# A change to a kernel

A Trainium2 kernel in Tile. Each change is traced through the code before it is run; then its result is given, and at the end why.

## The inputs

From the reference program:

~~~python
D_MODEL = 1024
BATCH = 1
SEQ = 256
DEPTH = 1
MEM_LEN = 256
DA_HEADS = 4
DA_HEAD_DIM = 64
DA_V_DIM = 2 * DA_HEAD_DIM
DA_QK_WIDTH = DA_HEADS * 2 * DA_HEAD_DIM
DA_WIDTH = DA_HEADS * DA_V_DIM
RW_HEADS = 4
RW_HEAD_DIM = 64
RW_WIDTH = RW_HEADS * RW_HEAD_DIM
RW_DECAY_LORA = 64
RW_AAA_LORA = 64
RW_GATE_LORA = 128
RW_COLS = 3 * RW_WIDTH + RW_DECAY_LORA + RW_AAA_LORA + RW_GATE_LORA
MEM_HEADS = 4
MEM_HEAD_DIM = 64
MEM_WIDTH = MEM_HEADS * MEM_HEAD_DIM
D_MIX = DA_WIDTH + RW_WIDTH + MEM_WIDTH
D_IN = 2 * DA_QK_WIDTH + DA_WIDTH + RW_COLS + MEM_WIDTH
Q_BLOCK = 128
N_GROUPS = 4
EXPERTS_PER_GROUP = 4
N_EXPERTS = N_GROUPS * EXPERTS_PER_GROUP
TOP_K_IN_GROUP = 2
D_EXPERT = 512
RMS_EPS = 1e-6
RW_GN_EPS = 64e-5
MASK_VALUE = -1e30
DEPTH_2 = 2
HEAD_DIM = 64
N_HEADS = D_MODEL // HEAD_DIM
A_HEADS = N_HEADS // 2
A_BRANCHES = ((128, 1), (512, 4), (2048, 16))
B_HEADS = N_HEADS - A_HEADS
B_Q_RANK = D_MODEL // 4
IDX_HEADS = 8
IDX_DIM = 32
TOPK_MAX = 256
def setup_inputs(seed=0):
    out = dict(first_inputs(seed))
    for name, value in second_inputs(seed + 1).items():
        if name != "x":
            out[name + "_2"] = value
    return out
def setup_inputs(seed=0):
    import zlib
    import numpy as np
    out = dict(_drawn_inputs(seed))
    spreads = {}
    factors = {'da_lambda_q2': 2.722,
     'da_lambda_k2': 22.514,
     'rw_w2': 22.561,
     'rw_k_k': 23.313,
     'rw_k_a': 3.92,
     'rw_gn_w': 18.435,
     'rw_gn_b': 29.231,
     'mem_norm': 7.357,
     'mem_q_norm': 7.652,
     'mem_k_norm': 8.0,
     'b_group_router': 15.965,
     'b_expert_router': 30.75,
     'final_g_2': 23.823,
     'hyb_cq_g_2': 49.007,
     'swa_sinks_2': 11.321,
     'da_q_norm': 8.0,
     'da_k_norm': 5.717,
     'da_lambda_q1': 46.376,
     'da_lambda_k1': 64.0,
     'da_subln': 6.274,
     'ffn_norm': 6.031,
     'norm_g_2': 2.695,
     'rel_bias_table_2': 3.867}
    for name, (base, spread) in spreads.items():
        noise = np.random.default_rng([zlib.crc32(name.encode()), seed]).standard_normal(out[name].shape)
        drawn = base * np.exp(spread * noise) if base else spread * noise
        out[name] = jnp.asarray(drawn.astype(out[name].dtype))
    for name, factor in factors.items():
        out[name] = (out[name] * factor).astype(out[name].dtype)
    return out
~~~

## The kernel

This version passes the check below. Parts that the changes do not touch are left out, as marked.

~~~python
import itertools
import math
from contextlib import ExitStack, contextmanager
import numpy as np
import concourse.bacc as _bacc
import concourse.bass as bass
import concourse.tile as _tile
from concourse import mybir
from concourse.bass_utils import run_bass_kernel_spmd as _run
F32 = mybir.dt.float32
F32R = mybir.dt.float32r
BF16 = mybir.dt.bfloat16
I32 = mybir.dt.int32
AF = mybir.ActivationFunctionType
OP = mybir.AluOpType
AX = mybir.AxisListType
PSUM = bass.MemoryType.PSUM
DRAM = bass.MemoryType.DRAM
# ... lines 19 to 24 stand in the diff
        nc = self.nc
        self.const = ctx.enter_context(tc.tile_pool(name="const", bufs=1))
        self.wk = ctx.enter_context(tc.tile_pool(name="wk", bufs=2))
        self.dram = ctx.enter_context(tc.tile_pool(name="dram", bufs=1, space=DRAM))
        self.raw0 = ctx.enter_context(tc.tile_pool(name="raw0", bufs=RAW))
        self.base = [self.raw0] * RAW
        self.wsp = ctx.enter_context(tc.tile_pool(name="wsp", bufs=NW))
        self.lend = ctx.enter_context(tc.tile_pool(name="lend", bufs=NV))
        self.ahead, self.nsc = [], 3
        self.n = 0
        self.setup()
    def nm(self, s):
        self.n += 1
        return f"{s}_{self.n}"
    @contextmanager
    def banks(self, **count):
        self.nbank = count
        with self.tc.tile_pool(name=self.nm("pp"), bufs=1, space=PSUM) as self.pp:
            yield
    def bank(self, tag):
        return self.pp.tile([128, 512], F32, name=self.nm(tag), tag=tag, bufs=self.nbank[tag])
    def acc(self):
        return self.bank("acc")
    def trp(self):
        return self.bank("tr")
    def rkb(self):
        return self.bank("rk")
    def setup(self):
        nc = self.nc
        self.ident = self.const.tile([128, 128], F32, name="ident")
# ... lines 55 to 65 left out
    def col(self, name, i=0, n=1):
        o = COLS[name][0]
        return self.cols[:, o + i:o + i + n]
    def load(self, src, pieces=1):
        if self.ahead:
            return self.ahead.pop(0)
        r = next(self.ring).tile([128, 4096], F32, name=self.nm("raw"), tag="raw")
        n = src.shape[-1] // pieces
        for i in range(0, src.shape[-1], n):
            self.nc.sync.dma_start(r[:, i:i + n], src[:, i:i + n])
        return r
    def split(self, x):
        nc = self.nc
        n = x.shape[-1]
        p = next(self.splits)
        hi, lo = (p.tile([128, 1024], F32, name=self.nm(z), tag=z).bitcast(F32R) for z in ("wh", "wl"))
        nc.scalar.copy(hi[:, :n], x)
        nc.vector.tensor_tensor(lo[:, :n], x, hi[:, :n].bitcast(F32), OP.subtract)
        return hi, lo
# ... lines 85 to 89 left out
    def rstd(self, ss, eps, out=None):
        r = self.wk.tile([128, ss.shape[-1]], F32, name=self.nm("rstd"), tag="rstd", bufs=8) if out is None else out
        self.nc.gpsimd.tensor_scalar(r, ss, eps, None, OP.add)
        self.nc.gpsimd.tensor_tensor(r, r, self.mhalf.to_broadcast(list(r.shape)), OP.pow)
# ... lines 94 to 99 left out
    def prep(self, h, gain, into=None):
# ... lines 101 to 103 left out
        def fill(t):
            for a in range(2):
# ... lines 106 to 113 left out
                g = self.col(gain, a * 4, 4)
                nc.vector.tensor_tensor(xf, p3, g.unsqueeze(2).to_broadcast([128, 4, 128]), OP.mult)
                nc.scalar.copy(dh, xf)
# ... lines 117 to 119 left out
    def proj2(self, w, ncol, xh, xl, first):
# ... lines 121 to 123 left out
        parts = [self.split(w[:, i * 1024:(i + 1) * 1024]) for i in range(8 * ncol // 1024)]
        def one(t, k):
            hi, lo = parts[k // kk]
# ... lines 127 to 139 left out
    def weights(self, extra, nsplit):
        with ExitStack() as st:
            pools = list(self.base)
            if extra:
                pools += [st.enter_context(self.tc.tile_pool(name=self.nm("raw"), bufs=extra))] * extra
# ... lines 145 to 155 left out
    def ffn(self, h, idx, x, follow):
# ... lines 157 to 160 left out
        wsrc = self.I[f"ffn{idx}"]
        for j in range(6):
            n = 512 if j < 5 else 256
            if j < 5:
                wg = self.load(wsrc[2 * j])
                g = self.proj2(wg, 512, xh, xl, j == 0)
                wu = self.load(wsrc[2 * j + 1])
                u = self.proj2(wu, 512, xh, xl, j == 0)
            else:
                wgu = self.load(wsrc[10])
                g = self.proj2(wgu[:, :2048], 256, xh, xl, False)
                u = self.proj2(wgu[:, 2048:], 256, xh, xl, False)
            for t in range(2):
# ... lines 174 to 182 left out
                nc.scalar.copy(dh, p3)
                nc.vector.tensor_sub(hl[:, 4 * j:4 * j + n // 128, t * 128:(t + 1) * 128], p3, dh.bitcast(F32))
        src = [wsrc[11 + b][:, :(4 if b < 5 else 2) * 1024] for b in range(6)]
        x, after = follow()
        list(self.project_back(src, hh, hl, h, range(22), TAIL[idx], after, scale=0.5))
        return x
    def bias_vectors(self):
        nc = self.nc
        oh = self.sb([1024], "bias_const")[:32, :2 * BL + 32]
        nc.scalar.dma_start(oh, self.I["bconst"])
        ps = self.trp()
        nc.tensor.matmul(ps[:32, :BL], oh[:, 2 * BL:], oh[:, :BL], start=True, stop=True)
        rows = oh[:, BL:2 * BL]
        nc.vector.tensor_add(rows, ps[:32, :BL], rows)
        self.bvec = self.dram.tile([32, BL], F32, name="bvec")
        nc.scalar.dma_start(self.bvec, rows)
    def load_bias(self, h0):
        b = self.ph.tile([128, 4, T], F32, name=self.nm("bias"), tag="bias", bufs=2)
        v = self.bvec
        src = bass.AP(v.tensor, v.offset + h0 * BL, [[1, 128], [BL, 4], [1, T]])
        self.nc.scalar.dma_start(b, src)
        return b
    def row_bc(self, cols):
# ... lines 206 to 210 left out
        nc.scalar.copy(bc, ps[:, :T])
        return bc
    def by_k(self, w, n, nk=8):
        kk = 1024 // n
        ps = [self.split(w[:, k * n:min(k + kk, nk) * n]) for k in range(0, nk, kk)]
# ... lines 216 to 220 left out
    def by_col(self, w, c, nk=8):
        hi, lo = self.split(w[:, c * nk * 128:(c + 1) * nk * 128])
# ... lines 223 to 237 left out
    def attn_scores(self, qT, kT, biases, sink=None, raw=False):
        nc, wk = self.nc, self.ph
        out, dens = [], []
        for e in range(2):
            r = slice(64 * e, 64 * e + 64)
            ps = self.acc()
            nc.tensor.matmul(ps[:, 0:128], qT[r, 0:128], kT[r, 0:128], start=True, stop=True)
            nc.tensor.matmul(ps[:, 128:384], qT[r, 128:256], kT[r, :], start=True, stop=True)
            s = wk.tile([128, 384], F32, name=self.nm("sc"), tag="sc", bufs=self.nsc)
            nm = wk.tile([128, 2], F32, name=self.nm("nm"), tag="nm", bufs=4)
# ... lines 248 to 258 left out
            if not raw:
                for b, sl in ((0, slice(0, 128)), (1, slice(128, 384))):
                    nc.vector.tensor_scalar(s[:, sl], s[:, sl], den[:, b:b + 1], None, OP.mult)
            out.append(s)
            dens.append(den)
        return (out, dens) if raw else out
    def attn_out(self, s2, v, vcol, oh, ol, j):
        nc, wk = self.nc, self.ph
        po = self.acc()
        for e in range(2):
            r = slice(64 * e, 64 * e + 64)
            pt = self.trp()
            for i in range(3):
                nc.tensor.transpose(pt[:, i * 128:(i + 1) * 128], s2[e][:, i * 128:(i + 1) * 128], self.ident)
            pT = wk.tile([128, 384], F32, name=self.nm("pT"), tag="pT", bufs=2)
            nc.scalar.copy(pT, pt[:, :384])
            c = vcol[e]
            nc.tensor.matmul(po[r, :T], v[0][:, c:c + 64], pT[:, :T], start=True, stop=False)
            nc.tensor.matmul(po[r, 128:T], v[1][:, c:c + 64], pT[:, T:], start=False, stop=True)
        nc.scalar.copy(oh[:, j, :], po[:, :T])
        nc.vector.tensor_sub(ol[:, j, :], po[:, :T], oh[:, j, :].bitcast(F32))
    def staggered(self, n, first, second, then=()):
        kept = first(0)
        then = iter(then)
        for j in range(n):
            ahead = first(j + 1) if j + 1 < n else next(then, None)
            second(j, kept)
            kept = ahead
        for _ in then:
            pass
    def project_back(self, wsrc, xh, xl, h, order, tail, after, scale=None, tags=("acc",) * 4):
        nc = self.nc
# ... lines 291 to 300 stand in the diff
            self.mm3(y[t][a], (xh[:, k, ts], xl[:, k, ts]), (parts[k][0][:, s], parts[k][1][:, s]), k == order[0],
                     k == order[-1])
        for k in order[:-tail]:
            for t in range(2):
                for a in range(2):
                    one(t, k, a)
        yield
        for t in range(2):
            for k in order[-tail:-1]:
                for a in range(2):
                    one(t, k, a)
            for a in range(2):
                one(t, order[-1], a)
                s = slice(a * 512, (a + 1) * 512)
                if scale is None:
                    nc.vector.tensor_add(h[t][:, s], y[t][a], h[t][:, s])
                else:
                    nc.vector.scalar_tensor_tensor(h[t][:, s], y[t][a], scale, h[t][:, s], OP.mult, OP.add)
            after(t)
    def o_tiles(self):
        return [self.ph.tile([128, 8, T], F32R, name=self.nm("o" + c), tag="o" + c, bufs=1) for c in "hl"]
    def evac_rows(self, ps, bc, scale, tag, bufs):
        x = self.ph.tile([128, T], F32, name=self.nm(tag), tag=tag, bufs=bufs)
        self.nc.vector.scalar_tensor_tensor(x, ps[:, :T], scale, bc, OP.mult, OP.mult)
        return x
    def head_bias(self, b, i):
        return b[:, i, 127::-1], b[:, i, ::-1]
    def swa(self, h, x, follow):
        W = self.I["swa"]
        xh, xl, rs = x
        kv = self.projN(self.by_k(self.load(self.I["swa_kv"]), 256), 0, 256, xh, xl, True)
        v = self.natural([ps[:, 128:] for ps in kv], self.pair(128, "vs0", "vs1"), rs)
        kT = [self.repeated_T([ps[:, 64 * g:64 * g + 64] for ps in kv], rs, "kT", 2) for g in range(2)]
        bc = self.row_bc(rs)
        oh, ol = self.o_tiles()
        raws, bias = {}, {}
        def first(j):
# ... lines 338 to 340 left out
            if c == 0:
                raws[g] = self.load(W[g])
            qT = self.evac_rows(self.projT(self.by_col(raws[g], c), xh, xl), bc, 0.125, "qT", 2)
            return self.attn_scores(qT, kT[g], [self.head_bias(bias[0], 2 * (j % 2) + e) for e in range(2)],
                                    self.col("sinks", 2 * j, 2))
        x, after = follow()
        self.staggered(8, first, lambda j, s2: self.attn_out(s2, v, [64 * (j // 4)] * 2, oh, ol, j),
                       self.project_back([W[2], W[3]], oh, ol, h, range(8), TAIL["swa"], after))
        return x
    def natural(self, ps, out, rs):
        for t in range(2):
            self.nc.scalar.activation(out[t], ps[t][:, :out[t].shape[-1]], AF.Copy, scale=rs[t])
        return out
    def repeated_T(self, ps, rs, tag, bufs):
        out = self.ph.tile([128, T], F32, name=self.nm(tag), tag=tag, bufs=bufs)
        pt = self.trp()
        n = ps[0].shape[-1]
# ... lines 358 to 366 left out
    def hyb(self, h, x, follow):
        nc, wk = self.nc, self.ph
        W = self.I["hyb"]
# ... lines 370 to 374 left out
        ps = self.projN(self.by_k(self.load(self.I["hyb_c"]), 296), 0, 296, xh, xl, True)
# ... lines 376 to 380 left out
        for t in range(2):
# ... lines 382 to 389 left out
            nc.vector.tensor_tensor(xf[:, :2], p3, self.col("cq_g", 0, 2).unsqueeze(2).to_broadcast([128, 2, 128]),
                                    OP.mult)
            ts = slice(t * 128, (t + 1) * 128)
            nc.scalar.copy(ch[:, :, ts], xf[:, :2])
            nc.vector.tensor_sub(cl[:, :, ts], xf[:, :2], ch[:, :, ts].bitcast(F32))
        v = {0: self.natural(self.projN(self.by_k(self.load(W[0]), 512), 0, 512, xh, xl),
# ... lines 396 to 399 left out
        def index():
            getq = self.by_k(self.load(self.I["hyb_q"]), 768, 2)
            qi = []
            for c in range(2):
                ps = self.projT(getq, ch, cl, 2, 512 + 128 * c)
                q = wk.tile([128, T], F32, name=self.nm("qi"), tag="qi", bufs=2)
                nc.scalar.copy(q, ps[:, :T])
                qi.append(q)
            for c in range(4):
                ps = self.projT(getq, ch, cl, 2, 128 * c)
                q = wk.tile([128, T], F32, name=self.nm("qb"), tag="qb", bufs=4)
                nc.scalar.activation(q, ps[:, :T], AF.Copy, scale=0.125)
                qb.append(q)
            score = None
            for hd in range(8):
                r = slice(32 * (hd % 4), 32 * (hd % 4) + 32)
                q = qi[hd // 4]
                ps = self.acc()
                nc.tensor.matmul(ps[:, 0:128], q[r, 0:128], kiT[r, 0:128], start=True, stop=True,
                                 tile_position=(32 * (hd % 4), 0))
                nc.tensor.matmul(ps[:, 128:384], q[r, 128:256], kiT[r, :], start=True, stop=True,
                                 tile_position=(32 * (hd % 4), 0))
                rl = wk.tile([128, 384], F32, name=self.nm("rl"), tag="sc", bufs=self.nsc)
                nc.scalar.activation(rl, ps[:, :384], AF.Relu)
                new = wk.tile([128, 384], F32, name=self.nm("score"), tag="score", bufs=3)
                for b, sl, cz in blocks:
                    nc.vector.scalar_tensor_tensor(new[:, sl], rl[:, sl], cw[b][:, 256 + hd:257 + hd],
                                                   cz if score is None else score[:, sl], OP.mult, OP.add)
                score = new
            for b, sl, _ in blocks:
                cur = score
                for it in range(8):
                    m8 = wk.tile([128, 8], F32, name=self.nm("m8"), tag="m8", bufs=2)
                    nc.vector.max(m8, cur[:, sl])
                    nxt = wk.tile([128, 384], F32, name=self.nm("rep"), tag="score", bufs=3)
                    nc.vector.match_replace(nxt[:, sl], m8, cur[:, sl], -3.0e38)
                    cur = nxt
                nc.vector.tensor_scalar(madd[:, sl], cur[:, sl], -2.0e38, -1.0e30, OP.is_gt, OP.mult)
        oh, ol = self.o_tiles()
        raws, bias = {}, {}
        def first(j):
            if j % 2 == 0:
                bias[0] = self.load_bias(2 * j)
            if j == 2:
                index()
            c = 2 * (j % 2)
            hb = [self.head_bias(bias[0], c + e) for e in range(2)]
            if j < 4:
                if j % 2 == 0:
                    raws[0] = self.load(W[1 + j // 2])
                qT = self.evac_rows(self.projT(self.by_col(raws[0], c), xh, xl), bc, 0.125, "qa", 2)
                kT = self.evac_rows(self.projT(self.by_col(raws[0], c + 1), xh, xl), bc, 1.0, "ka", 2)
                return self.attn_scores(qT, kT, hb)
            if j == 4:
                v[1] = self.natural(self.projN(self.by_k(self.load(W[3]), 512), 0, 512, xh, xl),
                                    self.pair(512, "ch", "cl"), rs)
                raws[0] = self.load(W[4])
            kT = self.evac_rows(self.projT(self.by_col(raws[0], j - 4), xh, xl), bc, 1.0, "ka", 2)
            bb = []
            for z in hb:
                t = wk.tile([128, 384], F32, name=self.nm("bb"), tag="bb", bufs=3)
                for (b, sl, _), zb in zip(blocks, z):
                    nc.gpsimd.tensor_tensor(t[:, sl], zb, madd[:, sl], OP.add)
                bb.append((t[:, :128], t[:, 128:]))
            return self.attn_scores(qb[j - 4], kT, bb)
        def second(j, s2):
            c = 128 * (j % 4)
            self.attn_out(s2, v[j // 4], [c, c + 64], oh, ol, j)
        x, after = follow()
        self.staggered(8, first, second,
                       self.project_back([W[5], W[6]], oh, ol, h, range(8), TAIL["hyb"], after))
        return x
    def mixers(self, x, more, follow):
        scratch, ph = ExitStack(), ExitStack()
        ph.enter_context(self.phase())
        self.rp = scratch.enter_context(self.tc.tile_pool(name="rp", bufs=2, side="right"))
        nc, wk = self.nc, self.ph
        self.c1 = self.rp.tile([128, NC1], F32, name="c1", tag="c1", bufs=1)
        self.cm = self.const.tile([128, NCM], F32, name="cm")
        (xh, xl, rs), fill = self.prep(x, "attn_g")
        fill(0)
        fill(1)
        bc = self.row_bc(rs)
        W = self.I["win"]
        nc.scalar.dma_start(self.cm, self.I["colsm"])
        half = lambda z: z.rearrange("p (k t) -> p k t", k=8).bitcast(F32R)
        def project(src, n, out, z=(xh, xl, rs)):
# ... lines 487 to 498 stand in the diff
            nc.sync.dma_start(mem[t], self.I["mem"][t * 128:(t + 1) * 128])
        m = next(self.ring).tile([128, 4096], F32, name="memT", tag="raw")
        xm, fill = self.prep(mem, "mem_g", (half(m[:, :2048]), half(m[:, 2048:])))
        fill(0)
# ... lines 503 to 522 stand in the diff
            for j in range(2):
                nc.tensor.transpose(ps[:, j * 128:j * 128 + 128], Y[:, 4 * t + 2 * j:4 * t + 2 * j + 2, :], self.ident)
            p3 = ps[:, :256].rearrange("p (j t) -> p j t", j=2)
            nc.scalar.copy(oh[:, 4:6, ts], p3)
# ... lines 527 to 532 stand in the diff
        pools = {"f": None, "w": self.wsp, "v": self.lend}
        for c, side in (("r", "right"), ("l", "left")):
            pools[c] = more.enter_context(self.tc.tile_pool(name=self.nm("half"), bufs=MOE_SLOTS.count(c), side=side))
        self.slots = [pools[c] for c in MOE_SLOTS]
        self.nsc = 4
        return logits
    def k1(self, name, i=0, n=None):
        o, w = COLS1[name]
        return self.c1[:, o + i:o + i + (w if n is None else n)]
    def sb(self, shape, tag, bufs=1, cls="a"):
        n = int(np.prod(shape))
        for size, count in CLASSES[cls]:
            if n <= size:
                pool = self.rp if cls == "r" else self.ph
                t = pool.tile([128, size], F32, name=self.nm(tag), tag=f"{cls}{size}", bufs=count)[:, :n]
                if len(shape) == 2:
                    return t.rearrange("p (a b) -> p a b", a=shape[0])
                if len(shape) == 3:
                    return t.rearrange("p (a b c) -> p a b c", a=shape[0], b=shape[1])
                return t
    def lent(self, tag):
        z = self.lend.tile([128, 1024], F32, name=self.nm("lent"), tag=tag)
        return [z[:, :512], z[:, 512:]]
    def rwkv_inputs(self, W, xh, xl, bc):
        nc = self.nc
        out = [self.sb([2, T], "mix", cls="r") for _ in range(4)]
        for n, i in enumerate(RW_ORDER):
            if n == 0:
                raw = self.load(W[0], 4)
                nc.sync.dma_start(self.c1, self.I["cols1"])
            elif n == 4:
                raw = self.load(W[1])
            ps = self.projT(self.by_col(raw, n % 4), xh, xl)
# ... lines 566 to 576 left out
    def rwkv(self, rw):
        nc = self.nc
        sb = lambda shape, tag, bufs=1: self.sb(shape, tag, cls="r")
# ... lines 580 to 585 left out
        half = sb([8], "half")
# ... lines 587 to 591 left out
        for src, bank, rows in ((zp, zp, slice(0, 64)), (ap, ap, slice(64, 128))):
# ... lines 593 to 597 left out
        (kk, a), (sg, invb), (sq, kn), (bo, N4) = self.lent("wh"), self.lent("wl"), two("sqkn"), two("boN4")
# ... lines 599 to 647 left out
        tiles = lambda z: [z[:, 0, :], z[:, 1, :]]
# ... lines 649 to 658 left out
        act.copy(bonus, bp[:, :8])
# ... lines 660 to 665 left out
        act.copy(g, gps.rearrange("p (i c) -> p i c", c=64))
# ... lines 667 to 671 left out
        (NN, N0T), (N2, N2T) = ([c8(z) for z in self.lent(tag)] for tag in ("wh", "wl"))
        XT, X = (sb([8, 64], z) for z in ("XT", "X"))
        hs = [slice(0, 4), slice(4, 8)]
        of = [(par, hp, e, slice(64 * par, 64 * par + 64), slice(64 * e, 64 * e + 64))
              for hp in range(2) for e in range(2) for par in range(2)]
        ck = lambda t, par: slice((2 * t + par) * 64, (2 * t + par) * 64 + 64)
        def against_kr(t, src, dst, banks):
            p3 = [b.rearrange("p (i t) -> p i t", i=4) for b in banks]
            for par, hp, e, cp, es in of:
                mm(p3[e][cp, 2 * t + hp, :], src[hp][es, ck(t, par)], KR[hp][es, :, ck(t, par)], start=True, stop=True)
            for e in range(2):
                vec.tensor_tensor(dst[:, 4 * t + e:4 * t + 4:2, :], p3[e][:, 2 * t:2 * t + 2, :], maskkr, OP.mult)
        def natural(src, dst, t, bank):
            for hp in range(2):
                s = (KR[hp][:, 0, t * 128:t * 128 + 128] if src is None else src[hp][:, t * 128:t * 128 + 128])
                o = (2 * t + hp) * 128
                tr(bank[:, o:o + 128], s, self.ident)
            act.copy(dst[:, hs[t], 0:64], bank[:, t * 256:t * 256 + 256].rearrange("p (i c) -> p i c", i=4))
# ... lines 690 to 710 left out
        for t in range(2):
            s = hs[t]
            act.copy(N2[:, s, :], chunks(t, b2, N0T, NN))
# ... lines 714 to 719 left out
        for t in range(2):
            s = hs[t]
            act.copy(N4[:, s, :], chunks(t, b4, N2T, N2))
# ... lines 723 to 733 left out
        for name, src in (("off16", v), ("off32", None), ("off64", nbT)):
            QT, G = (c8(z) for z in self.lent("wh"))
            bg, bx, bxt = self.rkb(), None if name == "off64" else self.rkb(), self.rkb()
            for t in range(2):
                s = hs[t]
                pool.tensor_tensor(QT[:, s, :], NT[:, s, :], m64(name), OP.mult)
                act.copy(G[:, s, :], chunks(t, bg, QT, X))
# ... lines 741 to 755 left out
            for t in range(2):
                natural(src, dst, t, bank)
            if name == "off32":
                bank = self.rkb()
                for t in range(2):
                    act.copy(KC[:, hs[t], 64:], chunks(t, bank, CR[:, :, 0:64], Vn))
# ... lines 762 to 768 left out
        for t in range(2):
# ... lines 770 to 774 left out
            act.copy(Z[:, hs[t], :], p3)
# ... lines 776 to 830 left out
        py, pe = self.rkb(), [self.rkb(), self.rkb()]
        for t in range(2):
# ... lines 833 to 839 left out
            act.copy(Y[:, s, :], p3)
# ... lines 841 to 870 left out
    def heads_T(self, xs, nj, gain, scale, tag):
        nc = self.nc
        out = self.sb([nj, T], tag, 1)
        for t in range(2):
            self.head_norm(xs[t], 2 * nj, xs[t])
            ps = self.trp()
            for j in range(nj):
                nc.tensor.transpose(ps[:, j * 128:j * 128 + 128], xs[t][:, j * 128:j * 128 + 128], self.ident)
            nc.vector.tensor_scalar(out[:, :, t * 128:t * 128 + 128],
                                    ps[:, :nj * 128].rearrange("p (j t) -> p j t", j=nj), gain, scale,
                                    OP.mult, OP.mult)
        return out
    def diff_consts(self):
        nc, sb = self.nc, self.sb
        pos = sb([2 + T], "pos").bitcast(I32)
        nc.scalar.dma_start(pos, self.I["pos"])
        lam = sb([256], "lam")
        nc.scalar.dma_start(lam, self.I["lam"])
        dist = sb([384], "dist")
        for b, sl, n in ((0, slice(0, 128), 128), (1, slice(128, 384), 256)):
            nc.vector.tensor_tensor(dist[:, sl], pos[:, b:b + 1].to_broadcast([128, n]), pos[:, 2:2 + n], OP.subtract)
            nc.gpsimd.affine_select(dist[:, sl], dist[:, sl], pattern=[[-1, n]], compare_op=OP.is_ge, fill=1.0e33,
                                    base=128 * b, channel_multiplier=1)
        ls = sb([2], "ls")
        lj = sb([64], "lj")
        for i in range(2):
            nc.vector.tensor_tensor_reduce(lj, lam[:, 128 * i:128 * i + 64], lam[:, 128 * i + 64:128 * i + 128], 1.0, 0.0,
                                           OP.mult, OP.add, ls[:, i:i + 1])
        nc.scalar.activation(ls, ls, AF.Exp)
        nlam = sb([1], "nlam")
        nc.vector.tensor_tensor(nlam, ls[:, 1:2], ls[:, 0:1], OP.subtract)
        nc.vector.tensor_scalar(nlam, nlam, -(0.8 - 0.6 * math.exp(0.0)), None, OP.add)
        return dist, nlam
    def diff_attn(self, qT, kT, v, dist, nlam, oh, ol):
        nc, sb = self.nc, self.sb
        parts = ((0, slice(0, 128)), (1, slice(128, 384)))
        po = [None, None]
        def first(h):
            bias = sb([384], "dbias", 2)
            nc.vector.tensor_scalar(bias, dist, -(2.0 ** (-8.0 * (h + 1) / 4)), None, OP.mult)
            bb = (bias[:, 0:128], bias[:, 128:])
            s, den = self.attn_scores(qT[:, h], kT[:, h], [bb, bb], raw=True)
            nc.vector.tensor_scalar(den[1], den[1], nlam, None, OP.mult)
            for b, sl in parts:
# ... lines 915 to 918 left out
        def second(h, s):
# ... lines 920 to 923 left out
            nc.scalar.copy(pT, pt[:, :384])
            hs = slice(128 * h, 128 * h + 128)
            if h == 0:
                po[:] = [self.acc(), self.acc()]
            nc.tensor.matmul(po[0][:, hs], pT[:, 0:128], v[0][:, hs], start=True, stop=True)
            nc.tensor.matmul(po[1][:, hs], pT[:, 128:256], v[0][:, hs], start=True, stop=False)
            nc.tensor.matmul(po[1][:, hs], pT[:, 256:384], v[1][:, hs], start=False, stop=True)
        self.staggered(4, first, second)
        for t in range(2):
            o = sb([512], "do", 1)
            nc.scalar.copy(o, po[t])
# ... lines 935 to 945 left out
            nc.vector.tensor_scalar(xf, ps.rearrange("p (h t) -> p h t", h=4), self.col("subln"),
                                    1.0 - (0.8 - 0.6 * math.exp(0.0)), OP.mult, OP.mult)
            ts = slice(t * 128, t * 128 + 128)
            nc.scalar.copy(oh[:, 0:4, ts], xf)
            nc.vector.tensor_sub(ol[:, 0:4, ts], xf, oh[:, 0:4, ts].bitcast(F32))
    def mem_attn(self, qT, kT, mkv, oh, ol):
        nc, sb = self.nc, self.sb
        def first(j):
            out = []
            for e in range(2):
                r = slice(64 * e, 64 * e + 64)
                ps = self.acc()
                s = sb([512], "ms", 4)
                nm, den = sb([2], "nm", 4), sb([2], "den", 4)
                for t in range(2):
                    sl = slice(t * 256, t * 256 + 256)
                    nc.tensor.matmul(ps[:, sl], qT[r, j, t * 128:t * 128 + 128], kT[r, j, :], start=True, stop=True)
                nc.vector.tensor_reduce(nm, ps.rearrange("p (t k) -> p t k", t=2), AX.X, OP.max, negate=True)
                for t in range(2):
                    sl = slice(t * 256, t * 256 + 256)
                    nc.scalar.activation(s[:, sl], ps[:, sl], AF.Exp, bias=nm[:, t:t + 1], accum_out=den[:, t:t + 1])
                nc.vector.reciprocal(den, den)
                for t in range(2):
                    sl = slice(t * 256, t * 256 + 256)
                    nc.vector.tensor_scalar(s[:, sl], s[:, sl], den[:, t:t + 1], None, OP.mult)
                out.append(s)
            return out
        def second(j, s2):
            po = self.acc()
            for e in range(2):
                r = slice(64 * e, 64 * e + 64)
                pt = self.trp()
                for kb in range(2):
                    for t in range(2):
                        nc.tensor.transpose(pt[:, kb * 256 + t * 128:kb * 256 + t * 128 + 128],
                                            s2[e][:, t * 256 + kb * 128:t * 256 + kb * 128 + 128], self.ident)
                pT = sb([512], "mpT", 2)
                nc.scalar.copy(pT, pt)
                c = 256 + 128 * j + 64 * e
# ... lines 985 to 992 stand in the diff
        L = self.const.tile([128, 2, 20], F32, name="L")
        rg = self.wk.tile([128, T], F32, name="rg", tag="bc", bufs=2)[:, :160].rearrange("p (k n) -> p k n", k=8)
        o = COLSM["router"][0]
        nc.gpsimd.tensor_tensor(rg, self.cm[:, o:o + 160].rearrange("p (k n) -> p k n", k=8),
                                self.col("moe_g", 0, 8).unsqueeze(2).to_broadcast([128, 8, 20]), OP.mult)
        rs = [None, None]
        def fill(t):
            hT = []
            for a in range(2):
                ps = self.trp()
                hT.append(self.wk.tile([128, 4, 128], F32, name=self.nm("hT"), tag="xf"))
                for i in range(4):
                    k = 4 * a + i
                    nc.tensor.transpose(ps[:, i * 128:i * 128 + 128], h[t][:, k * 128:k * 128 + 128], self.ident)
                nc.vector.tensor_copy(hT[a], ps.rearrange("p (k t) -> p k t", k=4))
            rs[t] = self.rms(h[t], D, 1.0 / 32)
            ps = self.acc()
            for k in range(8):
                nc.tensor.matmul(ps[:, :20], hT[k // 4][:, k % 4, :], rg[:, k, :], start=k == 0, stop=k == 7)
            o = COLSM["rbias"][0]
            nc.vector.scalar_tensor_tensor(L[:, t, :], ps[:, :20], rs[t], self.cm[:, o:o + 20], OP.mult, OP.add)
        return (L, rs), fill
    def moe(self, h, x):
        nc, wk = self.nc, self.ph
        mm, tr, tt = nc.tensor.matmul, nc.tensor.transpose, nc.vector.tensor_tensor
        cm = self.cm
        ck = lambda n: cm[:, COLSM[n][0]:COLSM[n][0] + COLSM[n][1]]
        st = lambda shape, tag, dt=F32: wk.tile([128] + shape, dt, name=self.nm(tag), tag=tag, bufs=1)
        bc = lambda z, *s: z.to_broadcast([128] + list(s))
# ... lines 1022 to 1028 left out
        for i, op in enumerate((OP.is_ge, OP.is_gt)):
# ... lines 1030 to 1048 left out
        for t in range(2):
            nc.scalar.copy(hx[t], h[t])
# ... lines 1051 to 1056 left out
        def gather(q, P):
            xe = self.wk.tile([128, 8, 256], F32, name=self.nm("xe"), tag="xl", bufs=1)
            for a in range(4):
                ps = self.trp()
                for i in range(2):
                    k = 2 * a + i
                    ks = slice(k * 128, k * 128 + 128)
                    for n, (part, t) in enumerate((z, t) for t in range(2) for z in (hx, hy)):
# ... lines 1065 to 1067 left out
                if a % 2:
                    for i in range(2):
                        k = 2 * a + i
                        nc.scalar.activation(xe[:, k, :], p3[:, i, :], AF.Copy, scale=self.col("moe_g", k))
                else:
                    tt(xe[:, 2 * a:2 * a + 2, :], p3, bc(self.col("moe_g", 2 * a, 2).unsqueeze(2), 2, 256), OP.mult)
# ... lines 1074 to 1114 left out
        W = self.I["moe"]
        slots = itertools.cycle(self.slots)
        def load(i, pieces=1):
            p = next(slots)
            cut = lambda r, o=0: [r[:, o:o + 1024], r[:, o + 1024:o + 2048]]
            if p is None:
                r = self.load(W[i], pieces)
                return cut(r), cut(r, 2048)
            out = []
            for j in range(2):
                p = next(slots) if j else p
                src = W[i][:, 2048 * j:2048 * j + 2048]
                if p in (self.wsp, self.lend):
                    r = [p.tile([128, 1024], F32, name=self.nm(z), tag=z) for z in ("wh", "wl")]
                    for z, c in zip(r, cut(src)):
                        nc.sync.dma_start(z, c)
                    out.append(r)
                else:
                    r = p.tile([128, 2048], F32, name=self.nm("half"), tag="half")
                    nc.sync.dma_start(r, src)
                    out.append(cut(r))
            return out
        y = [[self.acc(), self.acc()] for _ in range(2)]
        def slots_of(p):
# ... lines 1139 to 1145 left out
            nc.scalar.copy(PT, pt[:, :T])
# ... lines 1147 to 1152 left out
        def first(p):
# ... lines 1154 to 1157 left out
            for b in range(4):
                if b == 2:
                    PT, gate = slots_of(p)
                w = load(6 * p + b)
# ... lines 1162 to 1179 left out
            nc.scalar.copy(hT, pt)
            return hT, PT, gate
        def second(p, kept):
            hT, PT, gate = kept
            po = [self.trp(), self.trp()]
            for b in range(2):
                w = load(6 * p + 4 + b, 2 if p == 7 and b else 1)
                for i in range(2):
                    k = 2 * b + i
                    for a in range(2):
                        for e in range(2):
                            mm(po[a][e * 64:e * 64 + 64, :], hT[:, k * 128 + e * 64:k * 128 + e * 64 + 64],
# ... lines 1192 to 1194 left out
            for a in range(2):
                yf = self.wk.tile([128, 512], F32, name=self.nm("yf"), tag="xf")
                yh, yl = yr[:, 2 * a], yr[:, 2 * a + 1]
                nc.vector.tensor_scalar(yf, po[a], gate[:, 0:1], None, OP.mult)
                nc.scalar.copy(yh, yf)
# ... lines 1200 to 1209 left out
        x, after = follow()
# ... lines 1211 to 1216 left out
    def moe_overflow(self, h):
# ... lines 1218 to 1221 left out
        with tc.If(n > SLOTS, label="over", preferred_fallthrough_block=True):
            with tc.tile_pool(name="over", bufs=1) as p:
                xT = p.tile([128, 2, D], F32, name="oxT")
                for t in range(2):
                    hn = p.tile([128, D], F32, name=f"ohn{t}", tag="ohn")
                    nc.vector.tensor_scalar(hn, h[t], rs[t], None, OP.mult)
                    for a in range(2):
# ... lines 1229 to 1232 left out
                        nc.vector.tensor_tensor(
                            xT[:, t, a * 512:a * 512 + 512].rearrange("p (k t) -> p k t", k=4),
                            ps.rearrange("p (k t) -> p k t", k=4),
                            self.col("moe_g", 4 * a, 4).unsqueeze(2).to_broadcast([128, 4, 128]), OP.mult)
                ps = [self.acc(), self.acc()]
                with tc.For_i(0, 8) as pair:
                    for e in range(2):
                        w = []
                        for b in range(6):
                            wj = p.tile([128, 2048], F32, name=f"ow{e}{b}", tag=f"ow{b}")
                            src = self.I["moe"][bass.ds(pair * 6 + b, 1)].rearrange("a p n -> (a p) n")
                            nc.sync.dma_start(wj.rearrange("p (i n) -> p i n", i=2),
                                                src.rearrange("p (i e n) -> p i e n", i=2, e=2)[:, :, e, :])
# ... lines 1246 to 1248 left out
                        for t in range(2):
# ... lines 1250 to 1255 left out
                            hd = p.tile([128, 512], F32, name=f"oh{e}{t}", tag="oh")
# ... lines 1257 to 1264 left out
                            for a in range(2):
                                po = ps[a]
                                for k in range(4):
                                    o = (k % 2) * 1024 + a * 512
                                    mm(po, hT[:, k * 128:k * 128 + 128], w[4 + k // 2][:, o:o + 512], start=k == 0,
                                       stop=k == 3)
                                s = slice(a * 512, a * 512 + 512)
                                nc.vector.scalar_tensor_tensor(h[t][:, s], po, gate[:, t, :], h[t][:, s],
                                                               OP.mult, OP.add)
    def final(self, h, fg, out):
        nc = self.nc
        def fill(t):
# ... lines 1277 to 1280 left out
            for a, s in enumerate(halves):
# ... lines 1282 to 1287 left out
            for a, s in enumerate(halves):
# ... lines 1289 to 1294 left out
    def front(self, h):
# ... lines 1296 to 1301 left out
            self.ctx.enter_context(self.banks(acc=6, tr=2))
            with self.phase():
                y = self.moe(h, x)
        self.room(self.wk, 16)
        ahead = [self.load(self.I["ffn0"][0], 2)]
        self.moe_overflow(h)
        return y, ahead
    def run(self, out):
        nc = self.nc
        h = self.new_h()
        y, ahead = self.front(h)
        with self.weights(1, NV):
            self.ahead = ahead
            x = self.add(h, y, lambda: self.prep(h, "ffn_g0"))
            with self.phase():
                x = self.ffn(h, 0, x, lambda: self.prep(h, "hyb_g"))
            with self.phase():
                x = self.hyb(h, x, lambda: self.prep(h, "ffn_g1"))
            with self.phase():
                x = self.ffn(h, 1, x, lambda: self.prep(h, "ffn_g2"))
            with self.phase():
                x = self.ffn(h, 2, x, lambda: self.prep(h, "swa_g"))
            with self.phase():
                x = self.swa(h, x, lambda: self.prep(h, "ffn_g3"))
            with self.phase():
                fg = self.ph.tile([128, D], F32, name="fg", bufs=1)
                nc.scalar.dma_start(fg, self.I["final_g"])
                self.ffn(h, 3, x, lambda: self.final(h, fg, out))
SLOTS = 64
# ... lines 1331 to 1337 stand in the diff
NCM = 0
for _n, _w in (("router", 160), ("rbias", 20), ("ahead", 32), ("iota", 64), ("tri", 128), ("ones", 128)):
    COLSM[_n] = (NCM, _w)
    NCM += _w
# ... lines 1342 to 1348 stand in the diff
    COLS[name] = (NCOL, n)
    NCOL += n
for _i in range(4):
    _add(f"ffn_g{_i}", 8)
_add("hyb_g", 8)
_add("cq_g", 2)
for _n in ("attn_g", "mem_g", "moe_g"):
    _add(_n, 8)
_add("swa_g", 8)
_add("sinks", 16)
for _n in ("daq_g", "dak_g", "subln", "memq_g", "memk_g"):
    _add(_n, 1)
COLS1 = {}
NC1 = 0
for _n, _w in (("mu", 8), ("wa0k", 6), ("kk_g", 2), ("rk_g", 2), ("bsel", 2), ("wa2", 256), ("g2", 256), ("gn_w", 256),
               ("gn_b", 256), ("maskkr", 128), ("low8", 64), ("bd8", 64), ("eye", 64), ("off16", 64), ("off32", 64),
               ("off64", 64), ("keep", 260)):
    COLS1[_n] = (NC1, _w)
    NC1 += _w
def _blk(w, c0, n):
    k = w.shape[0] // 128
    return w[:, c0:c0 + n].reshape(k, 128, n).transpose(1, 0, 2).reshape(128, k * n)
def _cols(*ws):
    return np.concatenate([_blk(w, c, 128) for w in ws for c in range(0, w.shape[1], 128)], 1)
def pack_ffn(w1, w3, w2):
    out = []
    for j in range(5):
        out.append(_blk(w1, 512 * j, 512))
        out.append(_blk(w3, 512 * j, 512))
# ... lines 1378 to 1398 left out
def cols1(X):
    c = np.zeros((128, NC1), np.float32)
    def put(name, arr):
# ... lines 1402 to 1405 left out
        assert arr.shape == (128, n), (name, arr.shape)
# ... lines 1407 to 1429 left out
def pack(X):
# ... lines 1431 to 1433 left out
    def put(name, arr):
        o, n = COLS[name]
        assert arr.shape[1] == n, (name, arr.shape)
        c[:arr.shape[0], o:o + n] = arr
# ... lines 1438 to 1451 left out
    qa, ka, va, cq, kb, vb, ki, wi = np.split(w, np.cumsum([512, 512, 512, 256, 512, 512, 32]), axis=1)
# ... lines 1453 to 1460 left out
    put("daq_g", colvec(X["da_q_norm"][0]))
    put("dak_g", colvec(X["da_k_norm"][0]))
# ... lines 1463 to 1495 left out
    for p in range(8):
        gu = [np.concatenate([X["w_e_gate"][0, e], X["w_e_up"][0, e]], 1) for e in (2 * p, 2 * p + 1)]
        dn = [X["w_e_down"][0, e] for e in (2 * p, 2 * p + 1)]
        for ws in (gu, dn):
            blocks += [np.concatenate([w[c + 128 * i:c + 128 * i + 128] for i in range(2) for w in ws], 1)
                       for c in range(0, ws[0].shape[0], 256)]
# ... lines 1502 to 1507 left out
def kernel(**inputs):
    arrays = {k: np.ascontiguousarray(v) for k, v in pack(inputs).items()}
    nc = _bacc.Bacc("TRN2", target_bir_lowering=False, num_devices=1, dynamic_dma_scratch_size=512)
    I = {k: nc.dram_tensor(f"in_{k}", list(v.shape), mybir.dt.from_np(v.dtype), kind="ExternalInput").ap()
# ... lines 1512 to 1517 left out
~~~

## The check

Each version is built for the chip and then run in the instruction-level simulator with its race detector on. The run must end, and the outputs must be finite and agree with the reference within bounds. A version can fail by a data race, a semaphore race, a deadlock, NaN or inf, wrong values, a read of memory that it has not written, or a refusal by the build. The simulator fills memory that was never written with NaN and refuses most reads of bytes that still belong to an earlier tile. Tile gives a tile its slot at its first write; tiles of one tag take their slots in the order in which the code first writes them, while other ready work may be reordered; a deadlock over slots is found when the kernel is built.

## Change 1, to the kernel above

~~~diff
--- before.py
+++ after.py
@@ -19,6 +19,13 @@
 T = 256
 D = 1024
 RAW = 3
+class Joined:
+    def __init__(self, a, b):
+        self.a, self.b = a, b
+    def __getitem__(self, at):
+        p, k, t = at
+        n = self.a.shape[1]
+        return self.a[p, k, t] if k < n else self.b[p, k - n, t]
 class Net:
     def __init__(self, ctx, tc, I):
         self.ctx, self.tc, self.nc, self.I = ctx, tc, tc.nc, I
@@ -291,10 +298,13 @@
         y = [[self.bank(tags[2 * t + a]) for a in range(2)] for t in range(2)]
         order = list(order)
         parts = {}
-        for b, src in enumerate(wsrc):
-            wd = self.load(src)
-            for i in sorted(range(src.shape[-1] // 1024), key=lambda i: order.index(4 * b + i)):
-                parts[4 * b + i] = self.split(wd[:, i * 1024:(i + 1) * 1024])
+        raw = {}
+        for b in sorted(range(len(wsrc)), key=lambda b: order.index(4 * b)):
+            raw[b] = self.load(wsrc[b])
+            for k in [k for k in order if k not in parts]:
+                if k // 4 not in raw:
+                    break
+                parts[k] = self.split(raw[k // 4][:, k % 4 * 1024:(k % 4 + 1) * 1024])
         def one(t, k, a):
             ts = slice(t * 128, (t + 1) * 128)
             s = slice(a * 512, (a + 1) * 512)
@@ -487,12 +497,6 @@
             return self.natural(self.projN(self.by_k(self.load(src), n), 0, n, z[0], z[1]), out, z[2])
         rwkv = self.rwkv(self.rwkv_inputs(W, xh, xl, bc))
         next(rwkv)
-        dist, nlam = self.diff_consts()
-        k = project(W[3], 512, self.lent("wl"))
-        next(rwkv)
-        self.bias_vectors()
-        q = project(W[2], 512, self.lent("wh"))
-        next(rwkv)
         m = next(self.ring).tile([128, 4096], F32, name="mem", tag="raw")
         mem = [m[:, :D], m[:, D:2 * D]]
         for t in range(2):
@@ -503,20 +507,27 @@
         fill(1)
         mkv = project(self.I["memkv"], 512, [self.sb([512], "mkv") for _ in range(2)], xm)
         next(rwkv)
-        kT = self.heads_T(k, 4, self.col("dak_g"), 1.0, "dkT")
-        qT = self.heads_T(q, 4, self.col("daq_g"), 0.125, "dqT")
-        next(rwkv)
         qm = project(self.I["win_m"], 256, [self.sb([256], "mq") for _ in range(2)])
         mqT = self.heads_T(qm, 2, self.col("memq_g"), 0.125, "mqT")
-        next(rwkv)
         mkT = self.heads_T([z[:, :256] for z in mkv], 2, self.col("memk_g"), 1.0, "mkT")
         next(rwkv)
+        dist, nlam = self.diff_consts()
+        self.bias_vectors()
+        om = [wk.tile([128, 2, T], F32R, name=self.nm("om"), tag=n, bufs=1) for n in ("mh", "ml")]
+        k = project(W[3], 512, self.lent("wl"))
+        self.mem_attn(mqT, mkT, mkv, *om)
+        next(rwkv)
+        q = project(W[2], 512, self.lent("wh"))
+        kT = self.heads_T(k, 4, self.col("dak_g"), 1.0, "dkT")
+        next(rwkv)
+        qT = self.heads_T(q, 4, self.col("daq_g"), 0.125, "dqT")
         v = project(W[4], 512, [self.sb([512], "dv") for _ in range(2)])
+        next(rwkv)
+        next(rwkv)
         oh, ol = (self.wk.tile([128, 8, T], F32R, name=self.nm("o"), tag=n, bufs=1) for n in ("xh", "xl"))
         self.diff_attn(qT, kT, v, dist, nlam, oh, ol)
         Y = list(rwkv)[-1]
         scratch.close()
-        self.mem_attn(mqT, mkT, mkv, oh, ol)
         for t in range(2):
             ps = self.trp()
             ts = slice(t * 128, t * 128 + 128)
@@ -527,6 +538,7 @@
             nc.vector.tensor_sub(ol[:, 4:6, ts], p3, oh[:, 4:6, ts].bitcast(F32))
         W = self.I["wout"]
         logits, after = follow()
+        oh, ol = (Joined(z[:, :6, :], m) for z, m in zip((oh, ol), om))
         list(self.project_back([W[0], W[1]], oh, ol, x, MIX_ORDER, TAIL["mix"], after,
                                tags=("acc", "acc", "rk", "rk")))
         ph.close()
@@ -985,8 +997,8 @@
                 for kb in range(2):
                     nc.tensor.matmul(po[r, :T], mkv[kb][:, c:c + 64], pT[:, kb * 256:kb * 256 + 256],
                                      start=kb == 0, stop=kb == 1)
-            nc.scalar.copy(oh[:, 6 + j, :], po[:, :T])
-            nc.vector.tensor_sub(ol[:, 6 + j, :], po[:, :T], oh[:, 6 + j, :].bitcast(F32))
+            nc.scalar.copy(oh[:, j, :], po[:, :T])
+            nc.vector.tensor_sub(ol[:, j, :], po[:, :T], oh[:, j, :].bitcast(F32))
         self.staggered(2, first, second)
     def logits(self, h):
         nc = self.nc
@@ -1331,7 +1343,7 @@
 NW = 3
 NV = 2
 MOE_SLOTS = "fvvrrrrrllllwffww"
-MIX_ORDER = (0, 1, 2, 3, 6, 7, 4, 5)
+MIX_ORDER = (6, 7, 0, 1, 2, 3, 4, 5)
 TAIL = {"mix": 2, 0: 5, "hyb": 5, 1: 4, 2: 2, "swa": 3, 3: 4}
 RW_ORDER = (6, 2, 3, 0, 1, 4, 5, 7)
 COLSM = {}
@@ -1342,7 +1354,7 @@
 COLS = {}
 NCOL = 0
 CLASSES = {"r": ((8, 8), (128, 2), (260, 4), (512, 7), (1024, 5)),
-           "a": ((8, 12), (128, 1), (260, 2), (384, 3), (512, 7), (1024, 2))}
+           "a": ((8, 12), (128, 1), (260, 2), (384, 3), (512, 12), (1024, 2))}
 BL = 384
 def _add(name, n):
     global NCOL
~~~

### Trace

**Step 1. The diff in order.**
- `Joined`: new host class; indexing with `[p, k, t]` picks `a` for `k < 6`, else `b`.
- `project_back`: weight blocks are loaded in the order of `order.index(4 * b)`, and splits follow `order`. Touches raw slots and the `wh`/`wl` split slots.
- `mixers`, first part: `diff_consts`, `bias_vectors` and the k and q projections leave their early place. `mem_attn` moves ahead of `diff_attn`.
- New tiles `om`: tags `mh`, `ml`, [128, 2, 256] F32R in `self.ph`.
- `Joined(z[:, :6, :], m)` feeds `project_back`.
- `mem_attn` writes `oh[:, j, :]` instead of `6 + j`.
- `MIX_ORDER` becomes (6, 7, 0, 1, 2, 3, 4, 5).
- Class `a`, size 512: 7 slots become 12.

**Step 2. `Joined`.** The only use is `xh[:, k, ts], xl[:, k, ts]` in `one`, a three-part index with integer `k`. For k = 0: `a[:, 0, ts]`. For k = 5: `a[:, 5, ts]`. For k = 6: 6 − 6 = 0 in `om`. For k = 7: 1. The generator's `zip((oh, ol), om)` is evaluated before the rebinding, so it holds the old tiles. Both tiles are F32R, as the old operands were, and each pick is [128, 128]. The shapes and types handed to `mm3` match.

**Step 3. Who writes `om` before its read.** `mem_attn(mqT, mkT, mkv, *om)` runs `staggered(2, first, second)`: first(0), first(1), second(0), second(1). Second writes `oh[:, 0, :]`, then `oh[:, 1, :]`, each [128, 256], from `po[:, :T]`; the two heads fill rows 0–63 and 64–127. The subtraction fills the low part the same way. Both columns are complete. The old columns 6 and 7 of the `xh` tile are now never written; does anything read them? `z[:, :6, :]` cuts them off, and the printed tail of `mixers` touches only `4:6`. `om` lies in `ph`, which closes after the `list(self.project_back(...))` line.

**Step 4. The split loop, run for the mixer.** `order.index(0)` = 2 and `order.index(4)` = 6, so b = 0 comes first. Trip b = 0: raw[0] loaded; first k is 6, `6 // 4` = 1 is not in raw, break with nothing split. Trip b = 1: raw[1] loaded; splits 6, 7, 0, 1, 2, 3, 4, 5. Slices: k = 6 takes 2048:3072 of raw[1], k = 3 takes 3072:4096 of raw[0]. All eight parts exist before `one` runs. Two raw tiles are held at once against `RAW = 3`.

Do eight splits traced before any matmul deadlock over the slots? With only the three `wsp` slots, split 4 (part 1) waits on part 6, whose readers are the first four calls of `one`. Those need only `om` and part 6, not part 1. Allocation order equals consumption order, so each wait is on an earlier consumer. The tail is 2: parts 4 and 5 stay live through both `t`, two slots of three. No cycle forms here.

**Step 5. The same loop for `ffn`.** Order is 0..21 over six sources. Trip 0 splits 0–3 and breaks at 4; a middle trip b = 3 splits 12–15; b = 5 splits 20 and 21 from a 2048-wide source, slices 0:1024 and 1024:2048. This is the old order. `hyb` and `swa` with `range(8)` behave alike.

**Step 6. Accumulation flags.** `k == order[0]` now starts at 6, `k == order[-1]` stops at 5. Each of the four `y` banks receives its start matmul first, since part 6 runs for every (t, a) before part 7. Nothing else shares those banks.

**Step 7. The generator.** Old `next(rwkv)` calls: 7. New calls: one at the start, one after `mkv`, one after `mkT`, one after `mem_attn`, one after `kT`, two after `v`: 7. No StopIteration arises from the count, and `list(rwkv)[-1]` still gets what remains.

**Step 8. Moved reads.** `kT`, `qT`, `v`, `dist` and `nlam` are all produced before `diff_attn`. `mkv` is written before `mkT`, and `mem_attn` uses `mkv[kb][:, c:c + 64]` with c ≥ 256, outside the half normalised in place. All projections that read `xh`/`xl` precede the `oh` tiles of the same one-slot tags. `bvec` is still written inside `mixers`, ahead of `load_bias` in `hyb`.

**Step 9. Slots of class `a`.** Size 512, on the printed lines: mkv 2, mqT, mkT, then four `ms` and four `mpT`: exactly 12 even with no release, before the `dv` tiles. The `head_norm` scratch is unseen. Size 1024 (2 slots): bias_const, `kT`, `qT`; the third takes bias_const's slot after its DMA. Size 260 (2 slots): `mq` twice, released by `mqT`, then pos and lam. Size 8 (12 slots): `nlam` stays live while `mem_attn` takes 8; live tiles do not pass 12 on the printed lines, and slots come from those free.

**Step 10. Lent slots.** Tags `wh` and `wl` have two slots each in `lend`. `k` and `q` now meet other stages of `rwkv`. Could `q` and the `QT, G` tiles wait on each other? A `QT, G` tile is released by rwkv's own later instructions, which do not need `q`; `q` is released by `heads_T(q, ...)`, which does not need `QT`. The yield positions are left out, but neither chain on the printed lines contains the other.

**Step 11. Raw ring.** New order: W0, W1, mem, memT, memkv, win_m, W3, W2, W4, wout. At memkv the live set is memT and memkv, with mem finishing: three at most. The readers of each tile whose slot is taken again come earlier in the code.

**Step 12. Space.** Growth in `ph`: 5 × 2048 = 10240 bytes plus om 2 × 2048 = 4096, together 14336 per partition. Partial sum: raw0 49152, wsp 24576, lend 16384, rp classes 40256, c1 7264, class `a` now 40352, om 4096, `sc` 4608, giving 186688. `xh`/`xl` 16384, `xf` 4096, `bc` 2048 and the residual tiles of about 8192 bring it to 217408. The 224 KiB partition is 229376 bytes, and `dynamic_dma_scratch_size=512` asks for a small reserve. Roughly 11 KiB remain for constants and unseen `wk` tags, so the exact total cannot be formed. `scratch.close()` and `ph.close()` still come before the MoE half pools open, so later phases do not grow.

**Step 13. Weighing.** No printed line yields a stale read, an unwritten operand or a cycle. The riskiest new access is the read of `om` through `Joined` for parts 6 and 7, closed by `self.mem_attn(mqT, mkT, mkv, *om)` writing both columns and by `ph.close()` coming after the projection. What stays open is SBUF space with 14 KiB added, and slot pressure in unseen rwkv stages. The forecast is that the version passes, with a build refusal for space as the main alternative.

Verdict before the run: it passes the check (chance of passing: 77 in 100).

### Result

The version passed the check.

## Why change 1 passed

A near version deadlocked:

~~~text
DeadlockException: Deadlock detected!
Tile wl_479_2562 (needed by I-2564, InstDMACopy from kernel.py::1139) is waiting for a slot of tag 'wl' of pool 'lend' (bufs=2); all of that tag's slots are held by wl_430_2328, wl_432_2332.
Tile wh_478_2561 (needed by I-2563, InstDMACopy from kernel.py::1139) is waiting for a slot of tag 'wh' of pool 'lend' (bufs=2); all of that tag's slots are held by wh_429_2327, wh_431_2331.
Tile raw_456_2441 (needed by I-2442, InstDMACopy from kernel.py::82) is waiting for a slot of tag 'raw' of pool 'raw0' (bufs=3); all of that tag's slots are held by raw_354_1987, raw_363_2005, raw_428_2317.
[cut]
~~~

From that version to this one:

~~~diff
--- before.py
+++ after.py
@@ -299,8 +299,11 @@
         order = list(order)
         parts = {}
-        for b, src in enumerate(wsrc):
-            wd = self.load(src)
-            for i in sorted(range(src.shape[-1] // 1024), key=lambda i: order.index(4 * b + i)):
-                parts[4 * b + i] = self.split(wd[:, i * 1024:(i + 1) * 1024])
+        raw = {}
+        for b in sorted(range(len(wsrc)), key=lambda b: order.index(4 * b)):
+            raw[b] = self.load(wsrc[b])
+            for k in [k for k in order if k not in parts]:
+                if k // 4 not in raw:
+                    break
+                parts[k] = self.split(raw[k // 4][:, k % 4 * 1024:(k % 4 + 1) * 1024])
         def one(t, k, a):
             ts = slice(t * 128, (t + 1) * 128)
~~~

The change makes `MIX_ORDER` start with part 6, which lies in the second block of `wout`. The easiest place to break is the order in which `project_back` writes the `wh`/`wl` tiles. Tiles of one tag are first written in code order (the stated Tile rule), so in that order no unconsumed tile may hold the slot that the chain's next operand needs.

The passing version does this: `for k in [k for k in order if k not in parts]` with `if k // 4 not in raw: break` loads both blocks, then splits 6, 7, 0, 1, 2, 3, 4, 5, exactly the order in which `one` uses them.

The near version differs only here. Its old loop splits 0, 1, 2, 3, then 6, 7, 4, 5, while every bank starts with part 6. With three split slots, parts 0, 1 and 2 take them all. Their matmuls follow part 6 in the banks, and part 6 has no slot.

The printed part of the message fits, though it does not name the pair. `raw_354` and `raw_363` are nine names apart: one load and four splits of two tiles, so likely the two `wout` blocks, never freed. `raw_428` and the lend tiles 429 to 432 are likely MoE's first "fvv" loads, stuck downstream.

The kernel before the change had the same loop, but its order (0, 1, 2, 3, 6, 7, 4, 5) matched it.

The trace in hindsight. The forecast was right. Step 4 decided it: it ran the new loop, found that allocation order equals consumption order, and rejected a cycle. The recounts hold: seven `next(rwkv)` calls before and after, twelve 512-size tiles on the printed lines, 14336 bytes of growth and the partial sum 217408.

Step 4's three split slots rest on a left-out line for `self.splits`; the held `raw_354` fits fewer than four slots. Steps 9, 10 and 12 rested on the unseen `head_norm`, the unseen yield places in `rwkv`, and unseen `wk` tags. The pass settles the doubts about space and slot pressure for the build and the simulator; a chip run is not run.

To carry over. When a change reorders the consumption of tiles drawn from a small shared tag, list the order in which the code first writes them beside the order in which an accumulation chain uses them, and check that no unconsumed tile can hold the slot the chain's next operand needs.
